# A change to a kernel

A Trainium2 kernel in raw Bass. Each change is traced through the code before it is run; then its result is given, and at the end why.

## The inputs

From the reference program:

~~~python
D_MODEL = 1024
BATCH = 1
SEQ = 256
DEPTH = 1
MEM_LEN = 256
HD = 64
SB_HEADS = 8
FOX_HEADS = 8
MEM_HEADS = 4
MEM_HD = 128
D_SB = SB_HEADS * HD
D_FOX = FOX_HEADS * HD
D_MEM = MEM_HEADS * MEM_HD
N_BRANCH = 3
D_FF = 4 * D_MODEL
BLOCK_Q = 128
EPS = 1e-6
NEG_INF = -1e30
SPLITS = (D_SB, D_SB, D_SB, D_FOX, D_FOX, D_FOX, FOX_HEADS, D_MEM, N_BRANCH * D_MODEL)
D_IN = sum(SPLITS)
DEPTH_2 = 2
N_A_LAYERS = DEPTH_2 // 2
N_B_LAYERS = DEPTH_2 - N_A_LAYERS
Q_BLOCK = 128
NEG_INF_2 = -1e30
NORM_EPS = 1e-6
NSA_HEADS = 16
NSA_GROUPS = 4
NSA_HPG = NSA_HEADS // NSA_GROUPS
NSA_DH = 64
CMP_BLOCK = 32
CMP_STRIDE = 16
CMP_HIDDEN = 256
SLC_BLOCK = 64
SLC_TOP = 16
WINDOW = 512
FORCE_SCORE = 1e4
NSA_IN_WIDTH = NSA_HEADS * NSA_DH + 6 * NSA_GROUPS * NSA_DH + 3 * NSA_HEADS
MLA_HEADS = 8
QK_NOPE = 128
QK_ROPE = 64
MLA_V = 128
Q_LORA = 384
KV_LORA = 256
ROPE_THETA = 10000.0
FFN_HIDDEN = -(-8 * D_MODEL // (3 * 256)) * 256
_drawn_inputs = setup_inputs
def setup_inputs(seed=0):
    out = dict(first_inputs(seed))
    for name, value in second_inputs(seed + 1).items():
        if name != "x":
            out[name + "_2"] = value
    return out
def setup_inputs(seed=0):
    import zlib
    import numpy as np
    out = dict(_drawn_inputs(seed))
    spreads = {}
    factors = {'g_mix_norm': 4.832,
     'g_mem_norm': 8.0,
     'g_fox_q': 8.0,
     'g_fox_k': 8.0,
     'g_mem_q': 8.0,
     'g_mem_k': 8.0,
     'g_mlp_norm': 2.959,
     'a_attn_norm_2': 7.691,
     'a_q_norm_2': 8.0,
     'a_kcmp_norm_2': 8.0,
     'a_kslc_norm_2': 8.0,
     'a_kwin_norm_2': 8.0,
     'a_cmp_pos_k_2': 8.0,
     'a_cmp_pos_v_2': 8.0,
     'a_cmp_k_b1_2': 8.0,
     'a_cmp_v_b1_2': 38.463,
     'kv_norm_2': 8.0,
     'kv_c_norm_2': 8.0,
     'kv_k_norm_2': 8.0,
     'b_attn_norm_2': 8.0,
     'b_q_a_norm_2': 8.0,
     'b_q_norm_2': 8.0,
     'ffn_norm_2': 4.067}
    for name, (base, spread) in spreads.items():
        noise = np.random.default_rng([zlib.crc32(name.encode()), seed]).standard_normal(out[name].shape)
        drawn = base * np.exp(spread * noise) if base else spread * noise
        out[name] = jnp.asarray(drawn.astype(out[name].dtype))
    for name, factor in factors.items():
        out[name] = (out[name] * factor).astype(out[name].dtype)
    return out
~~~

## The kernel

This version passes the check below. Parts that the changes do not touch are left out, as marked.

~~~python
from contextlib import ExitStack
from dataclasses import dataclass
import numpy as np
import concourse.bass as bass
from concourse import mybir
F32 = mybir.dt.float32
F32R = mybir.dt.float32r
BF16 = mybir.dt.bfloat16
ALU = mybir.AluOpType
ACT = mybir.ActivationFunctionType
AX = mybir.AxisListType.X
EPS = 1e-6
NEG = -1e30
T = 256
# ... lines 15 to 32 left out
    found, out, off = [], [], 0
# ... lines 34 to 42 left out
    at = [i for i, c in enumerate(found) if c[:2] in MIXED]
# ... lines 44 to 48 left out
def columns():
    at, n = {}, 0
    for name, w in [
# ... lines 52 to 55 left out
            ("gns", 1), ("gnw", 1), ("gkk", 1), ("gqq", 1), ("posk", 16), ("posv", 16), ("b1k", 256), ("b1v", 256), ("gkv", 8), ("gmla", 8),
            ("w2k", 128), ("w2v", 128), ("grk", 64), ("grq", 64), ("gkc", 256), ("gqa", 384)]:
        at[name] = (n, w)
# ... lines 59 to 78 left out
def bank_pairs():
    at, turn = {}, 0
    for name, kt, widths in GEMMS:
        if name in ("flog", "ngate", "cmpk", "cmpv"):
            continue
        for b in range(len(widths)):
            at[name, b] = ((0, 1), (2, 3))[turn % 2]
# ... lines 86 to 103 left out
            turn += 1
    return at
PAIRS = bank_pairs()
SEMAPHORES = (
    "summed", "turned",
# ... lines 109 to 111 left out
class Book:
    def __init__(self, nc, ctx, known):
        self.known, self.at, self.seat = known, {}, {}
# ... lines 115 to 117 left out
    def after(self, *event):
        if self.known is None:
            return next(iter(self.sems.values())), 1
        name, value = self.known[event]
        return self.sems[name], value
# ... lines 123 to 133 left out
        self.e, self.seen = e, {}
    def wait_ge(self, sem, value):
        if self.seen.get(sem.name, 0) < value:
            self.seen[sem.name] = value
            self.e.wait_ge(sem, value)
# ... lines 139 to 142 left out
def heads(ap, d):
    return ap.rearrange("p (n d) -> p n d", d=d)
def half(h):
    return slice(h * 128, (h + 1) * 128)
def col4(c):
    return slice(c * 512, (c + 1) * 512)
class Memory:
    def __init__(self, nc, ctx):
        self.nc, self.made = nc, 0
        self.bank = [ctx.enter_context(nc.psum_tensor(f"ps{i}", [128, 512], F32))[:, :] for i in range(8)]
        sb, far = self.sb, self.far
        self.HT = (sb(ctx, [128, 8, T], F32R), sb(ctx, [128, 8, T], F32R))
# ... lines 155 to 165 left out
        self.half = far(ctx, [128, 16])
# ... lines 167 to 187 left out
    def sb(self, stack, shape, dt=F32):
        self.made += 1
        return stack.enter_context(self.nc.sbuf_tensor(f"t{self.made}", shape, dt))
# ... lines 191 to 193 left out
    def cols(self, *key, n=None):
        if key not in self.columns:
            assert n is not None and self.taken + n <= 640, key
# ... lines 197 to 199 left out
    def cst(self, name, rows=128):
        a, w = COLS[name]
        return self.C[0:rows, a:a + w] if a < MASK0 else self.late[0:rows, a - LATE0:a - LATE0 + w]
    def block_one(self, ctx):
        sb = self.sb
        L0 = ExitStack()
        self.o_sb = (sb(L0, [128, 4, T], F32R), sb(L0, [128, 4, T], F32R))
        self.FT = sb(L0, [128, 2, 64])
        self.sbq, self.sbk = sb(L0, [128, 4, T]), sb(L0, [128, 4, T])
        self.sbv = sb(L0, [128, 2, 512])
        fxq_, fxk_ = sb(L0, [128, 8, T]), sb(L0, [128, 8, T])
# ... lines 211 to 214 left out
        self.mqT, self.mkT = sb(L0, [128, 4, T]), sb(L0, [128, 4, T])
        self.mv = sb(L0, [128, 2, 512])
        M0 = ExitStack()
        self.mT = (sb(M0, [128, 8, T], F32R), sb(M0, [128, 8, T], F32R))
        self.stg0 = sb(M0, [128, 2, 528])
        self.memx = sb(M0, [128, 2, D])
        self.flt = sb(M0, [8, T])
        M0.close()
        self.o_fx = (sb(L0, [128, 4, T], F32R), sb(L0, [128, 4, T], F32R))
# ... lines 224 to 234 left out
    def ffn(self, f, kt):
        sb, F = self.sb, ExitStack()
        self.UT[f] = (sb(F, [128, kt, T], F32R), sb(F, [128, kt, T], F32R))
# ... lines 238 to 240 left out
    def block_two(self, ctx):
        sb = self.sb
        N = ExitStack()
        self.qA, self.qB = [sb(N, [128, 8, T], F32R)], [sb(N, [72, 8, T], F32R)]
        self.qA.append(sb(N, [128, 8, T], F32R))
        self.qB.append([x[0:72, 0:4, :].rearrange("p a (b t) -> p (a b) t", t=128) for x in self.HT])
        self.kA, self.kB = sb(N, [128, 4, 2, T], F32R), sb(N, [72, 4, 2, T], F32R)
# ... lines 248 to 252 left out
        S = ExitStack()
# ... lines 254 to 256 left out
        self.KD = [self.stg1[:, i, :].rearrange("p (g t) -> p g t", t=T) for i in range(2)]
        self.ngt = sb(N, [48, T])
# ... lines 259 to 275 left out
        self.o_lo = (sb(N, [128, 4, T], F32R), sb(N, [128, 4, T], F32R))
        N.close()
        self.ffn(1, 22)
        A = ExitStack()
        self.low = (sb(A, [128, 5, T], F32R), sb(A, [128, 5, T], F32R))
        self.kpe = sb(A, [128, 2, 64])
        self.vv = sb(A, [128, 2, D])
        self.qn, self.kn = sb(A, [128, 8, T]), sb(A, [128, 8, T])
        b0 = COLS["b1k"][0] - LATE0
        self.tabs = self.late[:, b0:b0 + 512].rearrange("p (i h j d) -> p i h j d", i=2, h=2, j=4)
# ... lines 286 to 294 stand in the diff
        self.PT2 = [self.qraw[:, 0, 0:512], self.qraw[:, 1, 0:512]]
        A.close()
        self.ffn(2, 22)
    def chunk(self, c):
        name, b, k, n, w, off = CHUNKS[c]
        raw = self.raw[:, c % R_RAW, 0:n * w]
        if c in ASIDE:
            return raw, self.aside[:, :, :].rearrange("p a d -> p (a d)"), self.qA[0][:, :, :].rearrange("p n t -> p (n t)")
        return raw, self.whi[:, c % R_CUT, 0:n * w], self.wlo[:, c % R_CUT, 0:n * w]
@dataclass
class Unit:
# ... lines 306 to 310 left out
    keys: int
    block: int
    rows: int
# ... lines 314 to 368 left out
def queries_of(m, u, n):
    hs = half(u.h)
    return m.qA[u.block][:, n, hs], m.qB[0][:, n, hs] if u.block == 0 else m.qB[1][u.h][:, n, :]
def scores_of(m, u):
    hs, out = half(u.h), []
    for a, n in enumerate(u.n):
        if u.kind == "fox":
            pairs = [(m.fxq[:, n, hs], m.fxk[:, n, 0:u.keys])]
        elif u.kind == "mem":
            pairs = [(m.mqT[:, n, hs], m.mkT[:, n, :])]
        elif u.kind == "main":
            g = (u.block * 8 + n) // 4
            qa, qb = queries_of(m, u, n)
            pairs = [(qa, m.kA[:, g, :, 0:u.keys]), (qb, m.kB[:, g, :, 0:u.keys])]
        elif u.kind == "few":
# ... lines 384 to 390 stand in the diff
def values_of(m, u):
    out, nkb = [], u.keys // 128
    for n in u.n:
        if u.kind == "fox":
            out.append((groups_of(u)[0], n * 64, [(128, m.fxv[:, b, n * 64:(n + 1) * 64]) for b in range(nkb)]))
        elif u.kind == "mem":
            out.append((groups_of(u)[0], n * 128, [(128, m.mv[:, b, n * 128:(n + 1) * 128]) for b in range(nkb)]))
        elif u.kind == "main":
            g = (u.block * 8 + n) // 4
# ... lines 400 to 413 left out
def maxima(m, u):
    return m.cols("mx", u.kind, u.block, u.h, u.n[0], n=u.rows)
# ... lines 416 to 420 left out
def tensor_program(e, m, book):
    after, bank = book.after, m.bank
    w = Passed(e)
    summed, turned = book.counter("summed"), book.counter("turned")
    held, turns = [None] * 8, [0]
    def take(k, *key):
        if held[k] is not None:
# ... lines 428 to 436 left out
    def turn(key, srcs, k=None):
        ps = take(spare() if k is None else k, *key)
        for j, s in enumerate(srcs):
            rows, n = s.shape
            t = e.transpose(ps[0:n, j * 128:j * 128 + rows], s, m.ident[0:rows, 0:rows])
        t.then_inc(*turned(("on", *key)))
    def turn4(key, src, n=4, k=None):
        turn(key, [src[:, j * 128:(j + 1) * 128] for j in range(n)], k)
    def gemm(c, x, ready, halves=(0, 1), js=None):
# ... lines 446 to 448 left out
        js = range(n) if js is None else js
# ... lines 450 to 470 left out
    def gemm_first(x):
        n, wd = CHUNKS[0][3:5]
        _, whi, wlo = m.chunk(0)
        js = [slice(j * wd, (j + 1) * wd) for j in range(n)]
# ... lines 475 to 516 left out
    def thin(c, k, tag):
        name, b, k0, n, wd, _ = CHUNKS[c]
        _, whi, wlo = m.chunk(c)
        o = take(k, name)[0:wd, 0:T]
# ... lines 521 to 533 left out
    def turn_half(tag, c, h):
        w.wait_ge(*after("gained", tag, c, h))
        turn4((tag, c, h), m.tmpa[:, h, col4(c)])
# ... lines 537 to 539 left out
    def turn_raw(tag, src, c, there, banks=(None, None)):
        for h in range(2):
            w.wait_ge(*after(*there(h)))
            turn4((tag, c, h), src[:, h, col4(c)], 4, banks[h])
    def turn_x(c):
        for h in range(2):
            w.wait_ge(*after("added", "dn0", c, h))
            turn4(("a", c, h), m.X[:, h, col4(c)])
    def scores(u, k, *ready):
        v = take(k, "s", u.of, u.i)
        first = True
        if mask_of(m, u) is not None:
            mask, c0 = mask_of(m, u)
            o = heads(v[:, 0:u.rows * u.keys], u.keys)[:, :, c0:c0 + mask.shape[1]]
            w.wait_ge(*after("masks"))
            e.matmul(o, m.identb[:], bm(mask, u.rows), start=True, stop=False, skip_group_check=True)
# ... lines 556 to 559 left out
        for c0, wd, pairs in products:
            for z, (l, r) in enumerate(pairs):
# ... lines 562 to 564 left out
                end = c0 == products[-1][0] and z == len(pairs) - 1
# ... lines 566 to 568 left out
    def turn_rows(u, P):
        w.wait_ge(*after("off", "s", u.of, u.i))
        p = P[u.i % len(P)]
        turn(("P", u.of, u.i), [p[:, a * u.keys + c:a * u.keys + min(c + 128, u.keys)]
                                  for a in range(u.rows) for c in range(0, u.keys, 128)])
    def weigh(u, PT, groups):
# ... lines 575 to 579 left out
        for g, o, blocks in values_of(m, u):
            k = banks[groups.index(g) % len(banks)]
            for c, (rows, v) in enumerate(blocks):
                t = e.matmul(bank[k][:, o:o + v.shape[1]], PT[u.i % len(PT)][0:rows, z * 128:(z + 1) * 128], v,
# ... lines 584 to 590 left out
    w.wait_ge(*after("zeros"))
    warm(2, 512)
    w.wait_ge(*after("ident"))
    x, ready = normed("x")
# ... lines 595 to 602 left out
    for h in range(2):
        w.wait_ge(*after("off", "sbqk", 0, h))
        turn4(("sb", 0, h), m.fxv[:, h, :])
    thin(4, 6, "x")
    gemm(5, x, ready)
    for h in range(2):
        w.wait_ge(*after("off", "sbqk", 1, h))
        turn4(("sb", 1, h), m.stg0[:, h, :])
# ... lines 611 to 614 left out
    for h in range(2):
        turn(("fl", h), [m.flt[:, half(h)]])
# ... lines 617 to 620 left out
    e.matmul(ps[:, 0:8], m.cst("upper"), m.FT[:, 0, 32:40], start=True, stop=True)
    e.matmul(ps[:, 8:16], m.cst("one"), m.FT[:, 0, 32:40], start=True, stop=False)
    e.matmul(ps[:, 8:16], m.cst("upper"), m.FT[:, 1, 32:40], start=False, stop=True).then_inc(*summed(("on", "F")))
    def stick_scores(p):
# ... lines 625 to 628 left out
        for c in range(2):
            hp = slice(64 * c, 64 * c + 64)
# ... lines 631 to 637 left out
    def stick_sums(p):
        for c in range(2):
            at = 384 * c
            w.wait_ge(*after("soft", p, c))
            e.matmul(bank[6 + c][:, 0:384], m.cst("negl"), m.E2[:, at:at + 384], start=False, stop=False,
                     skip_group_check=True)
            e.matmul(bank[6 + c][:, 128:256], m.cst("negone"), m.E2[:, at + 256:at + 384], start=False, stop=True,
                     skip_group_check=True).then_inc(*summed(("on", "stick", p, c)))
    def stick_values(p):
# ... lines 647 to 649 left out
        for c in range(2):
            at, o = 384 * c, ps[64 * c:64 * c + 64, 0:T]
# ... lines 652 to 656 left out
    def turn_fox(b, h):
        w.wait_ge(*after("masks"))
        v = heads(m.stg0[:, h, :], 66)
        w.wait_ge(*after("off", "fx", b, h))
        w.wait_ge(*after("cumulated", b, h))
        for c in range(2):
            turn(("fx", b, h, c), [v[:, 4 * c + j, :] for j in range(4)])
    def turn_heads(name, b, tag):
        for h in range(2):
            w.wait_ge(*after("off", name, b, h))
            turn4((tag, h), m.stg0[:, h, :])
# ... lines 668 to 709 left out
    def turn_branch(i, h):
        w.wait_ge(*after("off", "o", ("fox", "mem")[i - 1], h, 0))
        turn4(("o", i, h), m.o_tok[:, h, :])
# ... lines 713 to 728 left out
    for b, c in enumerate(range(31, 37)):
# ... lines 730 to 734 left out
        if b == 3:
            for h in range(2):
                w.wait_ge(*after("merged", 0, h))
                turn4(("mg", 0, h), m.mg[:, h, 0:512])
# ... lines 739 to 743 left out
    for h in range(2):
        w.wait_ge(*after("merged", 1, h))
        turn4(("mg", 1, h), m.mg[:, h, 512:1024])
# ... lines 747 to 755 left out
    up, ready = pieces(m.UT[0]), lambda k, h: after("off", "u", 0, k // 4, (k // 2) % 2)
# ... lines 757 to 760 left out
    def turn_dup(i, h):
        w.wait_ge(*after("doubled", i, h))
        turn(("dup", i, h), [m.dup[:, i, h, g, :, :].rearrange("p a d -> p (a d)") for g in range(4)], 2 + h)
    def turn_keys(b, h):
        w.wait_ge(*after("twice", "key", b, h))
        turn4(("key", b, h), m.key_stage[b, h])
    def turn_queries(b, h, c):
        w.wait_ge(*after("twice", "query", b, h, c))
        turn4(("query", b, h, c), m.query_stage[b, h, c])
# ... lines 770 to 782 left out
    def turn_hidden(i):
        w.wait_ge(*after("gelu", i))
        turn(("hid", i), [m.gy[:, 0:128], m.gy[:, 128:256]])
    def compressed(i):
        w2 = m.cst("w2k" if i == 0 else "w2v")
# ... lines 788 to 793 left out
    def turn_gates():
        w.wait_ge(*after("off", "ngate"))
        for h in range(2):
            turn(("ng", h), [m.ngt[:, half(h)]])
    x, ready = normed("n")
# ... lines 799 to 833 left out
    def turn_out(hg, h):
        w.wait_ge(*after("joined", hg, h, 2))
        turn4(("no", hg, h), m.ot[:, h, col4(hg)])
# ... lines 837 to 841 left out
    for i in range(35):
# ... lines 843 to 884 left out
        elif i == 17:
            w.wait_ge(*after("keys copied"))
            turn(("kst",), [m.kst[:]])
# ... lines 888 to 896 left out
    def turn_gated(f, b):
        for h in range(2):
            w.wait_ge(*after("product", f, b, h))
        turn(("u", f, b), [m.u[f][:, b % 2, h * 256 + k * 128:h * 256 + k * 128 + 128] for k in range(2) for h in range(2)])
    def gated(f, tag, first):
        x, ready = normed(tag)
# ... lines 903 to 918 left out
            if c == 120:
                turn_x(0)
    gated(1, "f1", 92)
    x, ready = normed("a")
    def turn_low(key, k0, n):
        for h in range(2):
            w.wait_ge(*after("off", key, 0, h))
            turn4(("low", key, h), m.tmpa[:, h, 512:768] if key == "kva" else m.tmpa[:, h, 0:384], n)
# ... lines 927 to 936 stand in the diff
    gemm(126, x, ready, (0,))
    turn_x(1)
    gemm(126, x, ready, (1,))
    gemm(127, x, ready)
    gemm(128, x, ready)
    turn_low("qa", 2, 3)
    gemm(129, x, ready)
    low_q, ready_q = pieces(m.low, 2), lambda k, h: after("off", "low", "qa", h)
    low_k, ready_k = pieces(m.low), lambda k, h: after("off", "low", "kva", h)
    gemm(130, low_q, ready_q, (0,))
    turn_low("kva", 0, 2)
    gemm(130, low_q, ready_q, (1,))
# ... lines 949 to 970 stand in the diff
    def mla_values(u):
        for h in range(u.h + 1):
            w.wait_ge(*after("off", "kvb", 2 + u.block, h))
        weigh(u, m.PT2, MLA_GROUPS)
    def turn_out_2(c, h):
        w.wait_ge(*after("off", "o", "mla", h, c))
        turn4(("mo", c, h), m.stg2[:, h, col4(c)])
    def out_2(k, h):
# ... lines 979 to 981 left out
    for i in range(9):
# ... lines 983 to 985 left out
            turn_rows(MLA[i - 2], m.P2)
        if i in (1, 2):
            gemm(136, low_k, ready_k, (i - 1,))
        elif i == 6:
            gemm(137, out_2, ready, (0,))
        elif i == 7:
            gemm(138, out_2, ready, (0,))
        if i >= 3:
# ... lines 994 to 1005 stand in the diff
            gemm(137, out_2, ready, (1,))
    gemm(138, out_2, ready, (1,))
    turn_out_2(1, 1)
    gemm(139, out_2, ready, (0,))
    gemm(140, out_2, ready, (0,))
    turn_half("f2", 0, 0)
    gemm(139, out_2, ready, (1,))
    turn_half("f2", 1, 0)
    gemm(140, out_2, ready, (1,))
    gated(2, "f2", 141)
def scalar_program(e, m, book):
    after = book.after
# ... lines 1018 to 1020 left out
    def bank(*key):
        return m.bank[book.seat[key]]
    def act(o, src, f, **k):
        return e.activation(o, src, f, **k)
    def copy(o, src, scale=1.0):
        return e.activation(o, src, ACT.Copy, scale=scale)
    def cut(c, j=None):
# ... lines 1028 to 1033 left out
        elif slot_before(c) is not None:
            w.wait_ge(*after("used", slot_before(c)))
        if j is None:
            copy(whi, raw).then_inc(*rounded(*[("hi", c, i) for i in range(n)]))
            return
        js = slice(j * wd, (j + 1) * wd)
        if name in GAINED:
            w.wait_ge(*after("late"))
            copy(whi[:, js], raw[:, js], m.cst(GAINED[name])[:, k + j:k + j + 1]).then_inc(*rounded(("hi", c, j)))
# ... lines 1043 to 1047 left out
    def split(key, dst, n=4):
        w.wait_ge(*after("on", *key))
        copy(dst, bank(*key)[:, 0:n * 128].rearrange("p (k t) -> p k t", t=128)).then_inc(*rounded(("hi of", *key)))
    def split_half(tag, c, h, buf=m.HT):
        split((tag, c, h), buf[0][:, 4 * c:4 * c + 4, half(h)])
    def split_gained(tag, g, c, h, buf):
        w.wait_ge(*after("on", tag, c, h))
        p = bank(tag, c, h)
        for j in range(4):
            k = 4 * c + j
            t = copy(buf[0][:, k, half(h)], p[:, j * 128:(j + 1) * 128], m.cst(g)[:, k:k + 1])
# ... lines 1059 to 1062 left out
    def sqx(n, rows=128):
        if squares[0] is not None:
            w.wait_ge(*after(*squares[0]))
        return m.sqx[0:rows, 0:n]
# ... lines 1067 to 1069 left out
    def square(key, src, n, scale=1.0):
        act(sqx(n), src, ACT.Square, scale=scale).then_inc(*out(("squared", *key)))
# ... lines 1072 to 1078 left out
    def place(key, dst, scale=1.0, rows=128, n=4):
        w.wait_ge(*after("on", *key))
        p = bank(*key)[0:rows, 0:n * 128].rearrange("p (k t) -> p k t", t=128)
        copy(dst, p, scale).then_inc(*out(("off", *key)))
    def emptied(key, dst, scale):
        w.wait_ge(*after("on", *key))
        copy(dst, bank(*key)[:, 0:dst.shape[1]], scale).then_inc(*out(("off", *key)))
# ... lines 1086 to 1107 left out
    for h in range(2):
        place(("sb", 0, h), m.sbq[:, :, half(h)], 0.125)
# ... lines 1110 to 1117 left out
    copy(m.flt[:], bank("flog")[0:8, 0:T]).then_inc(*out(("off", "flog")))
    cut(7)
    for h in range(2):
        place(("sb", 1, h), m.sbk[:, :, half(h)])
# ... lines 1122 to 1129 left out
    act(ex, na, ACT.Exp, scale=-1.0).then_inc(*out(("fl exp",)))
# ... lines 1131 to 1143 left out
        act(m.E2, m.E1, ACT.Exp, scale=-1.0).then_inc(*out(("z exp", p)))
# ... lines 1145 to 1151 left out
    def stick_out(p):
        w.wait_ge(*after("on", "sbo", p))
        copy(m.o_sb[0][:, p, :], bank("sbo", p)[:, 0:T]).then_inc(*rounded(("hi of", "sbo", p)))
    def place_fox(b):
        dst, g = ((m.fxq, "gfq"), (m.fxk, "gfk"))[b]
        for h in range(2):
            for c in range(2):
                place(("fx", b, h, c), dst[:, 4 * c:4 * c + 4, half(h)], m.cst(g, 66), 66)
# ... lines 1160 to 1190 left out
    def exponents(u, P, scale=None):
# ... lines 1192 to 1195 left out
        for a in range(u.rows):
            ks = slice(a * u.keys, (a + 1) * u.keys)
            t = act(P[u.i % len(P)][:, ks], s[:, ks], ACT.Exp, bias=mx[:, a:a + 1],
                    scale=1.0 if scale is None else scale[:, a:a + 1], accum_out=sum_of(m, u, a))
        t.then_inc(*out(("off", "s", u.of, u.i)))
    for h in range(2):
        place(("mq", h), m.mqT[:, :, half(h)], m.cst("gmq"))
# ... lines 1203 to 1209 left out
    for h in range(2):
        place(("mk", h), m.mkT[:, :, half(h)], m.cst("gmk"))
    for h in range(2):
        emptied(("mkv", 1, h), m.mv[:, h, :], rm[:, h:h + 1])
    def copy_rows(u, PT):
# ... lines 1215 to 1217 left out
        rows, n = min(u.keys, 128), -(-u.keys // 128) * u.rows * 128
        copy(PT[u.i % len(PT)][0:rows, 0:n], bank("P", u.of, u.i)[0:rows, 0:n]).then_inc(*out(("off", "P", u.of, u.i)))
# ... lines 1220 to 1287 left out
    def squares_by_head(name, b, h, n):
        if summed_last[h] is not None:
# ... lines 1290 to 1300 left out
    def place_keys(b, h):
        place_stack(("key", b, h), m.kA[:, :, b - 1, half(h)], m.kB[0:64, :, b - 1, half(h)], m.cst(("gns", "gnw")[b - 1]))
    def place_queries(b, h, c):
        n = slice(4 * c, 4 * c + 4)
        qb = m.qB[0][0:64, n, half(h)] if b == 0 else m.qB[1][h][0:64, n, :]
        place_stack(("query", b, h, c), m.qA[b][:, n, half(h)], qb, m.cst("gnq"))
# ... lines 1307 to 1327 left out
    copy(m.ngt[:], bank("ngate")[0:48, 0:T]).then_inc(*out(("off", "ngate")))
# ... lines 1329 to 1334 left out
    for h in range(2):
        w.wait_ge(*after("on", "nsc", 0, h))
        for i in range(2):
            src = heads(bank("nsc", 0, h)[:, i * 256:(i + 1) * 256], 64)
# ... lines 1339 to 1349 left out
    for i in range(35):
# ... lines 1351 to 1365 left out
        elif i == 18:
            w.wait_ge(*after("on", "kst"))
            copy(m.cA[:], bank("kst")[:, 0:60], m.cst("gnc")).then_inc(*rounded(("stacked", "kst")))
# ... lines 1369 to 1412 left out
        before = ("nwo", "mwo")[f - 1]
# ... lines 1414 to 1456 left out
    def raw_heads(name, b, h, dst, scale, n):
        emptied((name, b, h), dst, scale)
        if n:
            if name_of[h] is not None:
                w.wait_ge(*after("reduced", *name_of[h]))
            w.wait_ge(*after("off", name, b, h))
            act(m.squares[h], dst, ACT.Square).then_inc(*out(("squared", name, b, h)))
# ... lines 1464 to 1483 left out
    w.wait_ge(*after("scale", "qa", 1))
    for h in range(2):
        raw_heads("qb", 0, h, m.qraw[:, h, 0:512], m.cols("ss", "qa", h), 8)
    cut(133)
    w.wait_ge(*after("scale", "kva", 1))
    for h in range(2):
        raw_heads("kvb", 0, h, m.knr[:, h, 0:512], m.cols("ss", "kva", h), 4)
    cut(134)
# ... lines 1492 to 1503 stand in the diff
    cut(136)
    place(("qn", 1, 0), m.qn[:, 0:4, half(1)], m.cst("gqq"))
    for h in range(2):
        raw_heads("qb", 2, h, m.qraw[:, h, 1024:1536], m.cols("ss", "qa", h), 4)
    qsum = m.cols("qsum", n=32)
    for i in range(9):
        if i in (0, 2):
            place(("qn", i // 2, 1), m.qn[:, 4:8, half(i // 2)], m.cst("gqq"))
# ... lines 1512 to 1536 left out
def vector_program(e, m, book):
    after = book.after
    w = Passed(e)
    rests, out = book.counter("rests"), book.counter("vector_out")
    def bank(*key):
        return m.bank[book.seat[key]]
    def tt(o, a, b, op):
        return e.tensor_tensor(o, a, b, op)
    def cut(c, j=None):
        name, b, k, n, wd, _ = CHUNKS[c]
        raw, whi, wlo = m.chunk(c)
        js = slice(0, n * wd) if j is None else slice(j * wd, (j + 1) * wd)
        w.wait_ge(*after("hi", c, 0 if j is None else j))
        if name in GAINED:
            g = m.cst(GAINED[name])[:, k + j:k + j + 1]
# ... lines 1552 to 1555 left out
        if j is None:
# ... lines 1557 to 1562 left out
    def split(key, dst, n=4):
        w.wait_ge(*after("hi of", *key))
        p = bank(*key)[:, 0:n * 128].rearrange("p (k t) -> p k t", t=128)
        tt(dst[1], p, dst[0].bitcast(F32), ALU.subtract).then_inc(*rests(("off", *key)))
# ... lines 1567 to 1573 left out
    def split_gained(tag, g, c, h, buf):
        w.wait_ge(*after("hi of", tag, c, h))
        p = bank(tag, c, h)
        for j in range(4):
            k = 4 * c + j
            t = e.scalar_tensor_tensor(out=buf[1][:, k, half(h)], in0=p[:, j * 128:(j + 1) * 128], scalar=m.cst(g)[:, k:k + 1],
# ... lines 1580 to 1589 left out
    def scale_heads(key, src, dst, d):
        s = m.cols("ss", *key)
        w.wait_ge(*after("factor", *key[:-1], 1 if key[0].startswith("ns") else key[-1]))
        tt(dst, heads(src, d), bc(s, d), ALU.mult).then_inc(*out(("off", *key)))
    e.memset(m.sqx[:], 0.0).then_inc(*out(("zeros",)))
# ... lines 1595 to 1597 left out
    for j in range(4):
        t = e.tensor_scalar(m.HT[0][:, j, half(1)], bank("x", 0, 1)[:, j * 128:(j + 1) * 128], m.cst("gmix")[:, j:j + 1],
# ... lines 1600 to 1620 left out
    for h in range(2):
        w.wait_ge(*after("on", "fl", h))
        e.scalar_tensor_tensor(out=m.FT[:, h, 0:8], in0=bank("fl", h)[:, 0:8], scalar=r0[:, h:h + 1], in1=m.cst("bf"),
# ... lines 1624 to 1627 left out
    e.scalar_tensor_tensor(out=f, in0=z, scalar=0.0, in1=l, op0=ALU.min, op1=ALU.subtract).then_inc(*out(("off", "logf")))
# ... lines 1629 to 1633 left out
    def stick_soft(p):
        w.wait_ge(*after("z ln", p))
        for c in range(2):
            at = slice(384 * c, 384 * c + 384)
            e.scalar_tensor_tensor(out=m.E2[:, at], in0=m.bank[6 + c][:, 0:384], scalar=0.0, in1=m.E1[:, at], op0=ALU.max,
                                   op1=ALU.add).then_inc(*out(("soft", p, c)))
    def stick_out(p):
        w.wait_ge(*after("hi of", "sbo", p))
        tt(m.o_sb[1][:, p, :], bank("sbo", p)[:, 0:T], m.o_sb[0][:, p, :].bitcast(F32), ALU.subtract).then_inc(
            *rests(("off", "sbo", p)))
    def scale_staged(name, b, d, before):
        for h in range(2):
            w.wait_ge(*after("on", *before, h, *([1] if before[0] == "fx" else [])))
            dst = heads(m.stg0[:, h, :], 66)[:, :, 0:64] if name == "fx" else heads(m.stg0[:, h, 0:512], d)
            scale_heads((name, b, h), bank(name, b, h), dst, d)
# ... lines 1649 to 1678 left out
    def maximum(u, scale=None):
        mx = maxima(m, u)
        w.wait_ge(*after("on", "s", u.of, u.i))
        v = heads(bank("s", u.of, u.i)[:, 0:u.rows * u.keys], u.keys)
        t = e.tensor_reduce(mx, v, AX, ALU.max, negate=True)
        if scale is not None:
# ... lines 1685 to 1688 left out
    def copy_rows(u, PT):
# ... lines 1690 to 1692 left out
        rows, n = min(u.keys, 128), -(-u.keys // 128) * u.rows * 128
        e.tensor_copy(PT[u.i % len(PT)][0:rows, 0:n], bank("P", u.of, u.i)[0:rows, 0:n]).then_inc(
            *out(("off", "P", u.of, u.i)))
    def divide(g, n, d, dst, gates=None):
# ... lines 1697 to 1700 left out
        if gates is not None:
            tt(f, f, gates, ALU.mult).then_inc(*out(("gated", g)))
            w.wait_ge(*after("gated", g))
        tt(heads(dst, d), heads(bank("o", *g)[:, 0:n * d], d), bc(f, d), ALU.mult).then_inc(*out(("off", "o", *g)))
# ... lines 1705 to 1737 left out
    def add(name, b, h, scale=None):
        o = m.X[:, h, col4(b)]
        w.wait_ge(*after("on", name, b, h))
        if scale is None:
# ... lines 1742 to 1745 left out
    def add_and_gain_half(name, b, h, tag, g, before, scale=None):
# ... lines 1747 to 1750 left out
    def add_and_gain(name, b, tag, g, before, scale=None):
# ... lines 1752 to 1806 left out
    low_q, low_k = slice(64, 128), slice(0, 64)
    def stacked_keys(b, h):
        stacked(("key", b, h), m.kA[:, :, b - 1, half(h)], m.cst(("gns", "gnw")[b - 1]), low_k)
    def stacked_queries(b, h, c):
        stacked(("query", b, h, c), m.qA[b][:, 4 * c:4 * c + 4, half(h)], m.cst("gnq"), low_q)
    def sums_by_head(name, b, h, nh, n):
        w.wait_ge(*after("squared", name, b, h))
        e.tensor_reduce(m.cols("ss", name, b, h), heads(m.squares_n[h][:, 0:n], 64), AX, ALU.add).then_inc(
            *out(("reduced", name, b, h)))
    def twice(then, stage):
        v = heads(stage, 128)
        w.wait_ge(*after("scaled", *then))
        e.tensor_copy(v[:, :, 64:128], v[:, :, 0:64]).then_inc(*out(("twice", *then)))
    def scale_keys(b, h):
        stage = m.key_stage[b, h]
        w.wait_ge(*after("factor", "nsa", b, 1))
        tt(heads(stage, 128)[:, :, 0:64], heads(bank("nsa", b, h)[:, 0:256], 64), bc(m.cols("ss", "nsa", b, h), 64),
           ALU.mult).then_inc(*out(("off", "nsa", b, h), ("scaled", "key", b, h)))
        twice(("key", b, h), stage)
    def scale_queries(b, h):
        name = ("nsa", "nsq1")[b]
        w.wait_ge(*after("factor", name, 0, h))
        for c in range(2):
            f = m.cols("ss", name, 0, h)[:, 4 * c:4 * c + 4]
            tt(heads(m.query_stage[b, h, c], 128)[:, :, 0:64], heads(bank(name, 0, h)[:, c * 256:(c + 1) * 256], 64), bc(f, 64),
# ... lines 1832 to 1860 left out
    def shift(i, h):
        w.wait_ge(*after("on", "dup", i, h))
        p = bank("dup", i, h)[:, :].rearrange("p (g t) -> p g t", t=128)
        dst, src = ((m.KD[i][64:128, :, 0:127], p[64:128, :, 1:128]) if h == 0 else
                    (m.KD[i][64:128, :, 127:255], p[64:128, :, :]))
        e.tensor_copy(dst, src).then_inc(*out(("shifted", "dup", i, h)))
    def hidden(i):
# ... lines 1868 to 1870 left out
        tt(m.gx[:], m.bank[(0, 1)[i]][0:60, 0:256], m.cst(("b1k", "b1v")[i], 60), ALU.add).then_inc(
            *out(("off", ("cmpk", "cmpv")[i]), ("hidden", i)))
    added, late_joins = {}, [u.i - 1 for u in NSA[4:] if u.kind == "main" and u.opens]
    def join(g):
        hg, h, br = g
        gates = m.ng[:, h, :].rearrange("p (n c) -> p c n", c=3)[:, :, hg * 8:(hg + 1) * 8]
        dst, tmp = m.ot[:, h, col4(hg)], m.ob_tmp[:, hg, :]
# ... lines 1878 to 1880 left out
        if br:
# ... lines 1882 to 1885 left out
            tt(heads(f, 8), heads(f, 8), gates[:, 1:3], ALU.mult).then_inc(*out(("gated", hg, h)))
            w.wait_ge(*after("gated", hg, h))
            for i, o in ((1, dst), (2, tmp)):
                tt(heads(o, 64), heads(bank("o", hg, h, i)[:, :], 64), bc(f[:, i * 8 - 8:i * 8], 64), ALU.mult).then_inc(
# ... lines 1890 to 1894 left out
        tt(dst, dst, tmp, ALU.add).then_inc(*out(("joined", hg, h, 1 if br else 2)))
        added[hg] = hg, h, 1 if br else 2
    for i in range(35):
# ... lines 1898 to 1911 left out
        if i == 18:
# ... lines 1913 to 1916 left out
            e.scalar_tensor_tensor(out=a[low_k], in0=p[low_k], scalar=m.cst("gnc")[low_k], in1=a[low_k].bitcast(F32),
# ... lines 1918 to 1924 left out
        if i == 0:
            for h in range(2):
# ... lines 1927 to 1932 left out
                t.then_inc(*out(("gates but rows",)))
                first = o.rearrange("p (n c) -> p n c", c=3)[:, :, 0]
                w.wait_ge(*after("gates but rows"))
                tt(first, first, m.cst("rowv")[:, 0:1].to_broadcast([128, 16]), ALU.mult).then_inc(*out(("gates", 0)))
# ... lines 1937 to 1963 left out
    def gated(f, tag, first):
        name = ("gu0", "gu1")[f - 1]
        def product(b, h):
            hs = slice(h * 256, (h + 1) * 256)
# ... lines 1968 to 1970 left out
            tt(m.u[f][:, b % 2, hs], m.e1[f][:, b % 2, hs], bank(name, b, h)[:, 256:512], ALU.mult).then_inc(
# ... lines 1972 to 2011 left out
    def low_rank(name, h):
        n, g = (256, "gkc") if name == "kva" else (384, "gqa")
        dst = m.tmpa[:, h, 512:768] if name == "kva" else m.tmpa[:, h, 0:384]
# ... lines 2015 to 2017 left out
        w.wait_ge(*after("on", "f1", 1, 1))
        tt(dst, bank(name, 0, h)[:, 0:n], m.cst(g), ALU.mult).then_inc(*out(("off", name, 0, h)))
    def head_sums(name, b, h, n):
        w.wait_ge(*after("squared", name, b, h))
        e.tensor_reduce(m.cols("ss", name, b, h, n=n), heads(m.squares[h], 512 // n), AX, ALU.add).then_inc(
            *out(("reduced", name, b, h)))
    def keys(h, c):
        kn = m.cols("ksum", n=32)[:, 16 + h * 8 + 4 * c:20 + h * 8 + 4 * c]
# ... lines 2026 to 2038 stand in the diff
            w.wait_ge(*after("turned", "q", 0))
        else:
            w.wait_ge(*after("on", "low", "kva", 1))
            w.wait_ge(*after("turned", "k", 1))
            w.wait_ge(*after("table", 1, 1, 3))
        src, dst = heads(m.qraw[:, h, 0:512], 64), heads(m.ro[:, h, :], 64)
        x1, x2 = src[:, :, 0:32], src[:, :, 32:64]
        p = [heads(m.rt[:, j, 0:256], 32) for j in range(4)]
        for j in range(4):
            tt(p[j], (x1, x2, x1, x2)[j], bm(m.tabs[:, 0, h, j, :], 8), ALU.mult).then_inc(*out(("part", "q", h, j)))
        w.wait_ge(*after("part", "q", h, 1))
        tt(dst[:, :, 0:32], p[0], p[1], ALU.subtract).then_inc(*out(("first turned", "q", h)))
        w.wait_ge(*after("part", "q", h, 3))
        tt(dst[:, :, 32:64], p[2], p[3], ALU.add).then_inc(*out(("turned", "q", h)))
    def roped_keys(h, c):
# ... lines 2054 to 2066 stand in the diff
    for h in range(2):
        low_rank("qa", h)
    cut(130)
    for h in range(2):
        split(("low", "qa", h), both(m.low, 2, 5, h), 3)
    for h in range(2):
        low_rank("kva", h)
    cut(131)
    for h in range(2):
# ... lines 2076 to 2090 left out
    for h in range(2):
        keys(h, 0)
# ... lines 2093 to 2099 left out
    for h in range(2):
        keys(h, 1)
        roped_keys(h, 1)
    qsum = m.cols("qsum", n=32)
    for i in range(9):
# ... lines 2105 to 2118 left out
        if i >= 3:
            for g in MLA[i - 3].ends:
                w.wait_ge(*after("on", "kn", g[1], 1))
# ... lines 2122 to 2131 left out
    for b in range(2):
        add_and_gain_half("mwo", b, 0, "f2", G_FF1, ("kr", 1, 1))
    cut_by_piece(141)
    split_half("f2", 0, 0)
    add_and_gain_half("mwo", 0, 1, "f2", G_FF1, ("kr", 1, 1))
    split_half("f2", 1, 0)
    cut(142)
    add_and_gain_half("mwo", 1, 1, "f2", G_FF1, ("kr", 1, 1))
# ... lines 2140 to 2150 left out
def gpsimd_program(e, m, book, mem_d, c_d, g_d, p_d):
    after = book.after
# ... lines 2153 to 2193 left out
    def fox_rows(b):
        for h in range(2):
            head_factor(("fx", b, h), 8, *((1.0, 64 * EPS), (1.0 / 64, EPS))[b], "x")
            v = heads(m.stg0[:, h, :], 66)
# ... lines 2198 to 2235 left out
    for i, (dst, f, a, b) in enumerate(((m.qB[0], "p n t -> p (n t)", 0, 2048), (m.kB, "p g b t -> p (g b t)", 2048, 4096),
                                        (m.cB, "p g k -> p (g k)", 4096, 4216))):
        e.dma_start(dst[64:72].rearrange(f), p_d[:, a:b].bitcast(F32R)).then_inc(*places[i](("places", i)))
    def factors(name, b, hs, nh, a, eps, tag):
        s, r = m.cols("ss", name, b)[:, hs[0] * nh:(hs[-1] + 1) * nh], m.cols("rms", tag)[:, hs[0]:hs[-1] + 1]
        w.wait_ge(*after("reduced", name, b, hs[-1]))
        e.tensor_scalar(s, s, a, eps, ALU.mult, ALU.add).then_inc(*out(("mean", name, b, hs[-1])))
        w.wait_ge(*after("mean", name, b, hs[-1]))
        tt(s, s, m.half[:, 0:len(hs) * nh], ALU.pow).then_inc(*out(("power", name, b, hs[-1])))
        w.wait_ge(*after("power", name, b, hs[-1]))
        tt(heads(s, nh), heads(s, nh), bc(r, nh), ALU.mult).then_inc(*out(*[("factor", name, b, h) for h in hs]))
# ... lines 2247 to 2254 left out
    def blocks(i):
# ... lines 2256 to 2260 left out
        pos = m.cst(("posk", "posv")[i])
        for a in range(2):
            src = v[:, :, :, a:a + 15, 0]
            dst = m.blk[i][:, a * 8:(a + 1) * 8, :].rearrange("p k (g j) -> p k g j", g=4)
            add = pos[:, a * 8:(a + 1) * 8].unsqueeze(2).unsqueeze(3).to_broadcast([128, 8, 4, 15])
            tt(dst, src, add, ALU.add).then_inc(*out(*([("blocks", i)] if a else [])))
# ... lines 2267 to 2272 left out
    for h in range(2):
        src = p_d[:, 0:2048].rearrange("p (n t) -> p n t", t=T)[:, :, half(h)]
# ... lines 2275 to 2295 left out
    e.tensor_scalar(ss, ss, 1.0 / 64, EPS, ALU.mult, ALU.add).then_inc(*out(("mean cmp",)))
    w.wait_ge(*after("mean cmp"))
    tt(ss, ss, m.half[0:60, 0:1], ALU.pow).then_inc(*out(("rms cmp",)))
    w.wait_ge(*after("rms cmp"))
    w.wait_ge(*after("off", "cmp", 0))
    times(("keys",), m.kst[:, 0:64], m.kst[:, 64:128], ss)
    w.wait_ge(*after("keys"))
    e.tensor_copy(m.kst[:, 64:128], m.kst[:, 0:64]).then_inc(*out(("keys copied",)))
# ... lines 2304 to 2309 stand in the diff
            co, si = (m.cst(x)[:, h * 32:(h + 1) * 32] for x in ("cos", "sin"))
            g1, g2 = m.cst(g)[:, 0:32], m.cst(g)[:, 32:64]
            for j, (a, b) in enumerate(((co, g1), (si, g2), (si, g1), (co, g2))):
                tt(m.tabs[:, i, h, j, :], a, b, ALU.mult).then_inc(*out(("table", i, h, j)))
    w.wait_ge(*after("table", 1, 1, 3))
    def low_scale(name, h):
        s, n = m.cols("ss", name, h, n=1), 256 if name == "kva" else 384
        w.wait_ge(*after("squared", name, h))
        e.tensor_scalar(s, s, 1.0 / n, EPS, ALU.mult, ALU.add).then_inc(*out(("mean", name, h)))
# ... lines 2319 to 2322 left out
    def rope_key(h):
        if h:
            w.wait_ge(*after("turned", "k", 0))
        x1, x2, dst = m.kpe[:, h, 0:32], m.kpe[:, h, 32:64], m.rk[:, h, :]
# ... lines 2327 to 2330 left out
        tt(dst[:, 0:32], p[0], p[1], ALU.subtract).then_inc(*out(("first turned", "k", h)))
        w.wait_ge(*after("part", "k", h, 3))
        tt(dst[:, 32:64], p[2], p[3], ALU.add).then_inc(*out(("turned", "k", h)))
# ... lines 2334 to 2340 left out
    kn = m.cols("ksum")[:, 16:32]
    for h in range(2):
        kh, kc = kn[:, h * 8:h * 8 + 8], m.cols("ksum")[:, h * 8:h * 8 + 1]
# ... lines 2344 to 2346 left out
    def key_factors(c):
        kc = heads(kn, 8)[:, :, 4 * c:4 * c + 4]
        w.wait_ge(*after("mean k", 1))
        tt(kc, kc, heads(m.half[:, 0:8], 4), ALU.pow).then_inc(*out(("power k", c)))
        w.wait_ge(*after("power k", c))
        e.tensor_scalar(kc, kc, 192.0 ** 0.5, None, ALU.mult).then_inc(*out(("factor k", c)))
    def query_scales(c):
        s, rope_part = (heads(m.cols("qsum")[:, a:a + 16], 8)[:, :, 4 * c:4 * c + 4] for a in (16, 0))
# ... lines 2355 to 2361 left out
        tt(s, s, heads(m.half[:, 0:8], 4), ALU.pow).then_inc(*out(("scale q", c)))
    key_factors(0)
    w.wait_ge(*after("roped", "k", 1, 0))
# ... lines 2365 to 2368 left out
def sync_program(e, m, book, x_d, w_d, c_d, out_d):
    after = book.after
# ... lines 2371 to 2385 left out
    for c, (name, b, k, n, wd, off) in enumerate(CHUNKS):
# ... lines 2387 to 2389 left out
        if c == 0:
            for j in range(n):
                js = slice(j * wd, (j + 1) * wd)
# ... lines 2393 to 2396 left out
        before = c - R_RAW
        if before in PLAIN:
# ... lines 2399 to 2453 left out
def constants(i):
    f = np.float32
    c = np.zeros((128, NCOL), f)
# ... lines 2457 to 2461 left out
    t = np.arange(T).reshape(2, 128).T
# ... lines 2463 to 2481 left out
    for name, key in (("gfq", "g_fox_q"), ("gfk", "g_fox_k")):
        put_in(name, i[key].reshape(64, 1))
        c[64:66, COLS[name][0]] = 1.0
    for name, key in (("gnq", "a_q_norm_2"), ("gnc", "a_kcmp_norm_2"), ("gns", "a_kslc_norm_2"), ("gnw", "a_kwin_norm_2")):
        put_in(name, np.concatenate([i[key].reshape(64, 1)] * 2))
    put_in("gmix", i["g_mix_norm"][0].reshape(8, 128).T)
    put_in("gmem", i["g_mem_norm"][0].reshape(8, 128).T)
    put_in("gmq", i["g_mem_q"].reshape(128, 1))
    put_in("gmk", i["g_mem_k"].reshape(128, 1))
    put_in("gkk", i["kv_k_norm_2"][0:128].reshape(128, 1))
# ... lines 2492 to 2494 left out
    put_in("posk", i["a_cmp_pos_k_2"][0].reshape(16, 128).T)
    put_in("posv", i["a_cmp_pos_v_2"][0].reshape(16, 128).T)
    put_in("b1k", np.broadcast_to(i["a_cmp_k_b1_2"][0], (128, 256)))
    put_in("b1v", np.broadcast_to(i["a_cmp_v_b1_2"][0], (128, 256)))
    put_in("gkv", i["kv_norm_2"].reshape(8, 128).T)
    put_in("gmla", i["b_attn_norm_2"][0].reshape(8, 128).T)
# ... lines 2501 to 2506 left out
def position_rows():
# ... lines 2508 to 2511 left out
    t = np.arange(T, dtype=f)
    q = np.zeros((2, 4, 8, T), f)
    q[:, 0] = (-sl[:, None] * t).reshape(2, 8, T)
    q[:, 2] = np.broadcast_to(sl[:, None], (16, T)).reshape(2, 8, T)
# ... lines 2516 to 2519 left out
    k = np.zeros((2, 4, 4, 2, T), f)
    c = np.zeros((2, 4, 2, 60), f)
# ... lines 2522 to 2527 left out
def kernel(**inputs):
# ... lines 2529 to 2536 left out
        at = 0
# ... lines 2538 to 2540 left out
    for name, b, k, n, width, off in chunks:
# ... lines 2542 to 2548 left out
    for _ in range(2):
        nc = bacc.Bacc("TRN2", target_bir_lowering=False, num_devices=1)
        args = [nc.dram_tensor(f"in_{n}", a.shape, F32, kind="ExternalInput").ap() for n, a in arrays.items()]
        out = nc.dram_tensor("out_0", (1, T, D), F32, kind="ExternalOutput").ap()
# ... lines 2553 to 2555 left out
~~~

## The check

Each version is built for the chip and then run in the instruction-level simulator with its race detector on. The run must end, and the outputs must be finite and agree with the reference within bounds. A version can fail by a data race, a semaphore race, a deadlock, NaN or inf, wrong values, a read of memory that it has not written, or a refusal by the build. The simulator fills memory that was never written with NaN and refuses most reads of bytes that still belong to an earlier tile.

## Change 1, to the kernel above

~~~diff
--- before.py
+++ after.py
@@ -286,9 +286,10 @@
         self.stg2 = sb(A, [128, 2, D])
         self.rk = sb(A, [128, 2, 64])
         self.squares = [self.gB[:, G_FF0 % 2, col4(h)] for h in range(2)]
-        self.qr, self.kr = sb(A, [64, 8, T]), sb(A, [64, 8, T])
+        self.qr = sb(A, [128, 4, T])
         self.qraw = sb(A, [128, 2, 1536])
         self.knr = sb(A, [128, 2, D])
+        self.kr = sb(A, [128, 8, T])
         self.ro = self.tmpa[:, 1, :].rearrange("p (h d) -> p h d", h=2)
         self.rt = self.tmpa[:, 0, :].rearrange("p (j d) -> p j d", j=4)
         self.P2 = [self.knr[:, 0, 0:512], self.knr[:, 0, 512:1024], self.knr[:, 1, 0:512]]
@@ -384,7 +385,7 @@
             qa, qb = queries_of(m, u, n)
             pairs = [(qa, m.cA[:]), (qb, m.cB[:, u.block, :])]
         else:
-            pairs = [(m.qn[:, n, hs], m.kn[:, n, 0:u.keys]), (m.qr[:, n, hs], m.kr[:, n, 0:u.keys])]
+            pairs = [(m.qn[:, n, hs], m.kn[:, n, 0:u.keys]), (m.qr[:, n // 2, hs], m.kr[:, n, 0:u.keys])]
         w = u.keys * u.sets
         out.append((a * w, w, pairs))
     return out
@@ -927,10 +928,12 @@
     def turn_keys_2(h, c, k=None):
         w.wait_ge(*after("keyed", h, c))
         turn(("kn", h, c), [m.stg2[:, h, n * 128:(n + 1) * 128] for n in range(4 * c, 4 * c + 4)], k)
-    def turn_rope(tag, h, c, k=None):
-        w.wait_ge(*(after("turned", "q", h) if tag == "qr" else after("roped", "k", h, c)))
-        r3 = heads(m.ro[:, h, :], 64)
-        turn((tag, h, c), [r3[:, 4 * c + j, :] for j in range(4)], k)
+    def turn_rope_queries(h, k):
+        w.wait_ge(*after("turned", "q", h))
+        turn4(("qr", h), m.ro[:, h, :], 4, k)
+    def turn_rope_keys(h, c, k):
+        w.wait_ge(*after("roped", "k", h, c))
+        turn4(("kr", h, c), m.ro[:, h, c * 256:(c + 1) * 256], 2, k)
     def turn_query_2(h, c, k=None):
         w.wait_ge(*after("off", "qb", c + 1, h))
         turn(("qn", h, c), [m.qraw[:, h, n * 128:(n + 1) * 128] for n in range(4 * c + 4, 4 * c + 8)], k)
@@ -949,22 +952,21 @@
     gemm(131, low_k, ready_k)
     gemm(132, low_k, ready_k)
     gemm(133, low_q, ready_q)
-    turn_rope("qr", 0, 0, 6)
-    turn_rope("qr", 0, 1, 7)
+    turn_rope_queries(0, 6)
     gemm(134, low_k, ready_k)
-    turn_rope("qr", 1, 0, 4)
-    turn_rope("qr", 1, 1, 5)
-    turn_query_2(0, 0, 6)
+    turn_rope_queries(1, 4)
+    turn_query_2(0, 0, 7)
     gemm(135, low_q, ready_q, (0,))
-    turn_query_2(1, 0, 7)
+    turn_query_2(1, 0, 6)
     turn_keys_2(0, 0, 4)
-    turn_rope("kr", 0, 0, 5)
+    turn_rope_keys(0, 0, 5)
     gemm(135, low_q, ready_q, (1,))
     turn_keys_2(1, 0, 2)
-    turn_rope("kr", 1, 0, 3)
+    turn_rope_keys(1, 0, 3)
     def mla_scores(u):
         c = u.block
-        ready = [("off", "qr", u.h, c), ("off", "qn", u.h, c)]
+        w.wait_ge(*after("kr zeros"))
+        ready = [("off", "qr", u.h), ("off", "qn", u.h, c)]
         for h in range(u.h + 1):
             ready += [("off", "kn", h, c), ("off", "kr", h, c)]
         scores(u, S_BANKS["mla"](u.i), *ready)
@@ -994,12 +996,12 @@
             mla_values(MLA[i - 3])
         if i == 0:
             turn_keys_2(0, 1, 4)
-            turn_rope("kr", 0, 1, 5)
+            turn_rope_keys(0, 1, 5)
             turn_query_2(0, 1, 2)
         elif i == 1:
             turn_keys_2(1, 1, 3)
             turn_query_2(1, 1, 4)
-            turn_rope("kr", 1, 1, 2)
+            turn_rope_keys(1, 1, 2)
         elif i in (4, 6, 8):
             turn_out_2(*{4: (0, 0), 6: (0, 1), 8: (1, 0)}[i])
         if i == 8:
@@ -1492,12 +1494,10 @@
     for h in range(2):
         raw_heads("kvb", 1, h, m.knr[:, h, 512:1024], m.cols("ss", "kva", h), 4)
     cut(135)
-    for c in range(2):
-        place(("qr", 0, c), m.qr[:, 4 * c:4 * c + 4, half(0)], rows=64)
+    place(("qr", 0), m.qr[:, :, half(0)])
     for h in range(2):
         raw_heads("qb", 1, h, m.qraw[:, h, 512:1024], m.cols("ss", "qa", h), 4)
-    for c in range(2):
-        place(("qr", 1, c), m.qr[:, 4 * c:4 * c + 4, half(1)], rows=64)
+    place(("qr", 1), m.qr[:, :, half(1)])
     for h in range(2):
         raw_heads("kvb", 2, h, m.vv[:, h, 0:512], m.cols("ss", "kva", h), 0)
     place(("qn", 0, 0), m.qn[:, 0:4, half(0)], m.cst("gqq"))
@@ -2026,13 +2026,6 @@
         w.wait_ge(*after("factor k", c))
         tt(heads(m.stg2[:, h, col4(c)], 128), heads(m.knr[:, h, col4(c)], 128), bc(kn, 128), ALU.mult).then_inc(
             *out(("keyed", h, c)))
-    def place(key, dst, scale=None, rows=128):
-        w.wait_ge(*after("on", *key))
-        p = bank(*key)[0:rows, :].rearrange("p (k t) -> p k t", t=128)
-        if scale is None:
-            e.tensor_copy(dst, p).then_inc(*out(("off", *key)))
-        else:
-            e.tensor_scalar(dst, p, scale, None, ALU.mult).then_inc(*out(("off", *key)))
     def rope_queries(h):
         w.wait_ge(*after("off", "qb", 0, h))
         if h:
@@ -2054,13 +2047,21 @@
         k0 = 16 + h * 8 + 4 * c
         w.wait_ge(*after("factor k", c))
         w.wait_ge(*after("turned", "k", h))
-        w.wait_ge(*after("on", "qr", h, 1))
+        w.wait_ge(*after("on", "qr", h))
         tt(heads(m.ro[:, h, c * 256:c * 256 + 256], 64), m.rk[:, h, :].unsqueeze(1).to_broadcast([128, 4, 64]),
            bc(m.cols("ksum")[:, k0:k0 + 4], 64), ALU.mult).then_inc(*out(("roped", "k", h, c)))
     def place_keys_2(h, c):
-        place(("kn", h, c), m.kn[:, 4 * c:4 * c + 4, half(h)], m.cst("gkk"))
+        w.wait_ge(*after("on", "kn", h, c))
+        p = bank("kn", h, c).rearrange("p (k t) -> p k t", t=128)
+        e.tensor_scalar(m.kn[:, 4 * c:4 * c + 4, half(h)], p, m.cst("gkk"), None, ALU.mult).then_inc(*out(("off", "kn", h, c)))
     def place_rope(h, c):
-        place(("kr", h, c), m.kr[:, 4 * c:4 * c + 4, half(h)], rows=64)
+        w.wait_ge(*after("kr zeros"))
+        w.wait_ge(*after("on", "kr", h, c))
+        p = bank("kr", h, c)[:, 0:256].rearrange("p (k t) -> p k t", t=128)
+        for a in range(2):
+            rows = slice(64 * a, 64 * a + 64)
+            t = e.tensor_copy(m.kr[rows, 4 * c + a:4 * c + 4:2, half(h)], p[rows])
+        t.then_inc(*out(("off", "kr", h, c)))
     split_normed("a", 1)
     cut_by_piece(128)
     cut_by_piece(129)
@@ -2304,6 +2305,7 @@
     cubic(1)
     gelu(1)
     rms("nwo")
+    e.memset(m.kr[:], 0.0).then_inc(*out(("kr zeros",)))
     rms("dn0")
     for i, g in enumerate(("grq", "grk")):
         for h in range(2):
~~~

### Trace

1. Hunks in order.
 - Memory: `qr` goes from [64,8,T] to [128,4,T]. `kr` becomes [128,8,T] and moves behind `knr`, so `qraw` and `knr` shift down.
 - `scores_of`: the second MLA pair takes `m.qr[:, n // 2, hs]` over 128 rows.
 - PE helpers: `turn_rope` becomes `turn_rope_queries` (one turn of 4 blocks per h) and `turn_rope_keys` (2 blocks).
 - PE calls: qr goes to banks 6 and 4, qn to 7 and 6, kr to 5, 3, 5, 2. `mla_scores` waits on `kr zeros`, and the ready key becomes `("off","qr",u.h)`.
 - ScalarE: one `place` per h for qr.
 - VectorE: the local `place` goes; `roped_keys` waits on `("on","qr",h)`; `place_keys_2` is inlined; `place_rope` makes two copies.
 - GpSimd: `e.memset(m.kr[:], 0.0)` between `rms("nwo")` and `rms("dn0")`.

2. Does the new query layout match the new key layout? `m.ro[:, h, :]` is 512 wide, 8 heads of 64. `turn4` slices 128 columns per block, so block j holds heads 2j and 2j+1. After the transpose, rows 0–63 are head 2j and rows 64–127 are head 2j+1. `place(("qr", 0), m.qr[:, :, half(0)])` copies [128,4,128] from 512 bank columns, with default rows=128, n=4 and scale 1.0. For n=5, `n // 2` is 2, and head 5 sits in rows 64–127 of block 2. The layouts agree on the query side.

3. Keys: `m.ro[:, h, c * 256:(c + 1) * 256]` has two blocks. For c=1, block 0 is heads 4 and 5, block 1 is heads 6 and 7. In `place_rope`, a=0 writes rows 0–63 of heads `4:8:2` = 4, 6 from `p[0:64]` of shape [64,2,128]; a=1 writes rows 64–127 of `5:8:2` = 5, 7. For c=0 these are 0, 2 and 1, 3. Source and destination shapes match. Both start at partition 0 or 64, and the source is PSUM with one input, which the Trainium skill's PSUM page allows VectorE to read.

4. Does the other head in a query block leak into the score? For n=5 the stationary block carries heads 4 and 5, while `kr[:, 5, :]` has data only in rows 64–127. Rows 0–63 must be zero. The memset covers all of `kr`, and the copies touch only rows 64·(n%2). Zero times a finite query adds nothing. Values close provided the memset comes first and survives.

5. Memset ordering. `place_rope` has `w.wait_ge(*after("kr zeros"))` before its writes; `mla_scores` has it before PE reads the zero rows. The event name matches `out(("kr zeros",))`. GpSimd emits it well before MLA and it carries no added wait, so no cycle goes through it.

6. Does the memset land on live data, since it runs during the first feed-forward of block two? Region A starts after `N.close()` and `self.ffn(1, 22)`; the latter makes `UT[1]` of 2·22·1024 = 45056 bytes per partition. In A: low 10240, kpe 512, vv 8192, qn 8192, kn 8192, stg2 8192, rk 512 make 44032. qr adds 4096 to 48128, qraw 12288 to 60416, knr 8192 to 68608. `kr` is therefore 68608–76800 from the base. At its old place a memset would have met the feed-forward buffers; here it lies beyond `UT[1]` by 23552 bytes.

7. What else does that feed-forward own? Lines 238 to 240 are left out. The uses `m.u[f][:, b % 2, hs]` and `m.e1[f][:, b % 2, hs]` with h·256 columns suggest [128,2,512] each, 4096 bytes apiece, which would end at 53248. That stays short of 68608. The exact lines are not visible, so this rests on the printed uses.

8. Older owners of those bytes lie in N. `rms("nwo")` precedes the memset; its body is left out. Its name and the key pattern place it on the sums of the nwo result, which follow the nwo matmuls. Those are the final consumers of the attention output, and matmuls complete in program order as the Trainium skill's TensorE page states. Attention scores and value products are earlier on that queue. Nothing printed shows a later reader of N.

9. Shifted `qraw` (48128–60416) now overlaps where u and e1 of feed-forward 1 would sit. Its first writer is `raw_heads("qb", 0, ...)`, waiting for the qb matmul. That follows `gated(1, "f1", 92)` on PE, whose turns wait for `("product", f, b, h)`, VectorE's last read of e1 and write of u. The overlap is ordered. `knr` is written later still, from kvb. Feed-forward 2 reuses these bytes only after gemm 140 on PE, behind all MLA products. No old-tile access results.

10. Space: formerly 8192+8192 for qr and kr, now 4096+8192. The stack shrinks by 4096 bytes.

11. PSUM banks. qr 0 takes 6, qr 1 takes 4, qn(0,0) takes 7, qn(1,0) takes 6, kn(0,0) takes 4, kr(0,0) takes 5. `take` consults `held[k]`; its wait is left out. Banks 7 and 5 were formerly taken by qr halves, so their older holders had to be empty at least as early. Bank 6's second holder depends on `off qr 0`; bank 4's on `off qr 1`; both come from scalar's `place`.

12. Deadlock through those? Scalar runs `place(("qr", 0))`, then qb 1 (gemm 133 by order), then `place(("qr", 1))`. PE turns qr 0 after gemm 133, turns qr 1 after 134, then `turn_query_2(0, 0, 7)` waits on `off qb 1 0`. Scalar's place of qr 0 needs only PE's turn of it; raw_heads for qb 1 needs only 133. `turn_query_2(1, 0, 6)` then needs qr 0 placed, which scalar does without waiting for qn. No cycle appears.

13. Removed waits. Old `roped_keys` waited for `("on","qr",h,1)`; the single turn increments on its last of four transposes, so `("on","qr",h)` covers all reads of `ro[:, h]` before overwriting. The removed vector `place` had the wait `("on", *key)`; both inlined bodies keep it.

14. Is the first of the two `kr` copies covered by the increment on the second? The Trainium skill's TensorE page calls the VectorE queue strict FIFO, and its VectorE page describes the next op held while the pipe drains. The two copies start in different quadrants, and the second differs from the first in input and output quadrant, so by that page it starts only when earlier Vector instructions have finished. The increment therefore covers both, and bank release is sound.

15. Stale names: `("kr", 1, 1)` in `add_and_gain_half` is still turned and placed under that key. Old `("qr",h,c)` keys are gone from all printed lines; left-out ones cannot be judged.

16. Forecast: nothing printed leads to a fault. The riskiest access is the early memset of `kr`; its position after `knr`, past the feed-forward buffers, together with `rms("nwo")` before it, closes it, and `after("kr zeros")` orders later use. A pass is expected.

Verdict before the run: it passes the check (chance of passing: 82 in 100).

### Result

The version passed the check.

## Why change 1 passed

A near version failed with a data race:

~~~text
RaceCondition: Serialization hazard (Pool instruction with Q7 core 4 writing SBUF partitions 64-79 then Pool instruction with Q7 core 0 writing SBUF partitions 64-79): the earlier instruction is Pool instruction #141 and engine Pool is only synchronized with Pool instructions through #140 when the current instruction issues; two Q7 cores both reading, or both writing, the same 16 SBUF partitions at the same time can corrupt data and hang the Pool engine (seen on trn2 hardware). Make the Pool engine wait for the earlier instruction's completion before it issues the current one.
Earlier instruction:
[cut]
~~~

From that version to this one:

~~~diff
--- before.py
+++ after.py
@@ -2306,6 +2306,5 @@
     gelu(1)
     rms("nwo")
-    e.memset(m.kr[64:128, 0:8:2, :], 0.0)
-    e.memset(m.kr[0:64, 1:8:2, :], 0.0).then_inc(*out(("kr zeros",)))
+    e.memset(m.kr[:], 0.0).then_inc(*out(("kr zeros",)))
     rms("dn0")
     for i, g in enumerate(("grq", "grk")):
~~~

The place most likely to break is the new zero fill of `kr` on the Pool engine. This version issues `e.memset(m.kr[:], 0.0)` once over 128 partitions from start 0, with no wait between it and `rms("nwo")`.

The message states the rule: two Q7 cores both writing the same 16 partitions need the earlier Pool instruction to complete first. Cores are counted from the operand's start partition. The full fill gives partitions 64-79 to core 4.

The near version began with `e.memset(m.kr[64:128, 0:8:2, :], 0.0)`, where start 64 gives partitions 64-79 to core 0. That matches the message's later writer. Its earlier one, Pool instruction #141 with core 4 on 64-79, is likely the last instruction of `rms("nwo")`, whose body is left out. Pool was synchronized only through #140. The second half-fill covers partitions 0-63, so it cannot be the writer named.

With the whole-tile fill, every core keeps its own 16 partitions, as in `rms("nwo")`, so this hazard asks for no wait between the two. The zeros then reach their users through `w.wait_ge(*after("kr zeros"))` in `place_rope` and `mla_scores`.

On a chip. No chip run of this version is shown, and a pass in the simulator leaves that open.

The trace in hindsight. The trace covered the zero rows, the placement and the `kr zeros` waits (steps 4 to 6), but never asked which Q7 cores write which partitions, which is what the near version failed on.

Step 6 says "At its old place a memset would have met the feed-forward buffers". Against the `UT[1]` end it counted, 45056, the old `kr` began at 52224, so it lies clear; only the buffers guessed in step 7, ending at 53248, would meet it.

Steps 6 to 9 lean on left-out lines for the feed-forward buffers and for `rms`, and steps 11 and 12 on `take` and the chunk table. Step 12 says that `raw_heads` for qb 1 "needs only 133", but the printed body also waits for VectorE through `w.wait_ge(*after("reduced", *name_of[h]))` once `name_of[h]` is set, a wait that the deadlock check left out. The pass settles the placement, bank and deadlock doubts for the simulator only.

To carry over. When a Pool fill is added on a partition slice, count its Q7 cores from the slice's start partition and compare with every Pool instruction before or after it that no wait or drain orders with it; if another core writes the same 16 partitions, a completion wait or an explicit drain must stand between them.
